# A change to a kernel

A Trainium2 kernel in Tile. Each change is traced through the code before it is run; then its result is given, and at the end why.

## The inputs

From the reference program:

~~~python
D_MODEL = 2048
BATCH = 1
SEQ = 256
DEPTH = 1
ATTN_HEADS = 16
ATTN_HEAD_DIM = D_MODEL // ATTN_HEADS
ATTN_WIDTH = ATTN_HEADS * ATTN_HEAD_DIM
DILATED_PATTERNS = ((128, 1), (512, 4), (2048, 16))
ATTN_BLOCK = 128
SSM_EXPAND = 2
SSM_INNER = SSM_EXPAND * D_MODEL
SSM_HEAD_DIM = 64
SSM_HEADS = SSM_INNER // SSM_HEAD_DIM
SSM_GROUPS = 8
SSM_STATE = 128
SSM_CONV = 4
SSM_CHUNK = 128
SSM_CONV_DIM = SSM_INNER + 2 * SSM_GROUPS * SSM_STATE
RMS_EPS = 1e-6
IN_SIZES = (ATTN_WIDTH, ATTN_WIDTH, ATTN_WIDTH, ATTN_WIDTH,
            SSM_INNER, SSM_CONV_DIM, SSM_HEADS, D_MODEL, D_MODEL)
N_IN = 4 * ATTN_WIDTH + SSM_INNER + SSM_CONV_DIM + SSM_HEADS + 2 * D_MODEL
kernel_name = 'hybrid_dilated_attn_ssd_block'
_drawn_inputs = setup_inputs
def setup_inputs(seed: int = 0) -> dict:
    key = jax.random.key(seed)
    ks = jax.random.split(key, 16)
    f32 = jnp.float32
    def dense(k, fan_in, fan_out):
        return jax.random.normal(k, (DEPTH, fan_in, fan_out), f32) * fan_in ** -0.5
    def gain(k, n):
        return 1.0 + 0.02 * jax.random.normal(k, (DEPTH, n), f32)
    x = jax.random.normal(ks[0], (BATCH, SEQ, D_MODEL), f32)
    norm_w = gain(ks[1], D_MODEL)
    w_in = dense(ks[2], D_MODEL, N_IN)
    conv_w = jax.random.normal(ks[3], (DEPTH, SSM_CONV, SSM_CONV_DIM), f32) * SSM_CONV ** -0.5
    conv_b = 0.01 * jax.random.normal(ks[4], (DEPTH, SSM_CONV_DIM), f32)
    u = jax.random.uniform(ks[5], (DEPTH, SSM_HEADS), f32)
    dt0 = jnp.exp(u * (math.log(0.1) - math.log(0.001)) + math.log(0.001))
    dt_bias = dt0 + jnp.log(-jnp.expm1(-dt0))
    a_log = jnp.log(jax.random.uniform(ks[6], (DEPTH, SSM_HEADS), f32, 1.0, 16.0))
    d_skip = gain(ks[7], SSM_HEADS)
    ssm_norm_w = gain(ks[8], SSM_INNER)
    w_attn_branch = dense(ks[9], ATTN_WIDTH, D_MODEL)
    w_ssm_branch = dense(ks[10], SSM_INNER, D_MODEL)
    w_out = dense(ks[11], D_MODEL, D_MODEL)
    final_norm_w = 1.0 + 0.02 * jax.random.normal(ks[12], (D_MODEL,), f32)
    return {'x': x, 'norm_w': norm_w, 'w_in': w_in, 'conv_w': conv_w, 'conv_b': conv_b,
            'dt_bias': dt_bias, 'a_log': a_log, 'd_skip': d_skip, 'ssm_norm_w': ssm_norm_w,
            'w_attn_branch': w_attn_branch, 'w_ssm_branch': w_ssm_branch, 'w_out': w_out,
            'final_norm_w': final_norm_w}
def setup_inputs(seed=0):
    import zlib
    import numpy as np
    out = dict(_drawn_inputs(seed))
    spreads = {}
    factors = {'norm_w': 3.446,
     'conv_b': 27.121,
     'd_skip': 64.0,
     'ssm_norm_w': 28.607,
     'final_norm_w': 8.424}
    for name, (base, spread) in spreads.items():
        noise = np.random.default_rng([zlib.crc32(name.encode()), seed]).standard_normal(out[name].shape)
        drawn = base * np.exp(spread * noise) if base else spread * noise
        out[name] = jnp.asarray(drawn.astype(out[name].dtype))
    for name, factor in factors.items():
        out[name] = (out[name] * factor).astype(out[name].dtype)
    return out
~~~

## The kernel

This version passes the check below.

~~~python
from contextlib import ExitStack
import numpy as np
import concourse.bass as bass
import concourse.tile as tile
from concourse import mybir
from concourse._compat import with_exitstack
F32 = mybir.dt.float32
F32R = mybir.dt.float32r
AF = mybir.ActivationFunctionType
ALU = mybir.AluOpType
PSUM = bass.MemoryType.PSUM
P = 128
S = 256
D = 2048
NH = 16
INNER = 4096
GROUPS = 8
SH = 64
EPS = 1e-6
KT = D // P
UNIT = 1024
UK = 8
UB = 2
SCALE = float(P) ** -0.5
N_RAW = 6
DT_LAG, CB_LAG, GT_LAG, TURN_LAG, Y_LAG, S_LAG = 2, 2, 1, 2, 3, 2
NEG = -1.0e30
OFF_Q, OFF_K, OFF_V, OFF_ZA = 0, D, 2 * D, 3 * D
OFF_ZS = 4 * D
OFF_X = OFF_ZS + INNER
OFF_B = OFF_X + INNER
OFF_C = OFF_B + GROUPS * P
OFF_DT = OFF_C + GROUPS * P
OFF_GA = OFF_DT + SH
OFF_GS = OFF_GA + D
def weight_plan():
    plan = []
    def cols(tag, src, off, n_kt):
        plan.append((tag, "a", src, off, n_kt, P))
    for g in range(GROUPS):
        cols(("B", g), "w_in", OFF_B + g * P, KT)
        cols(("C", g), "w_in", OFF_C + g * P, KT)
        if g == 0:
            plan.append((("dt", 0), "a", "w_in", OFF_DT, KT, SH))
        for t in range(4 * g, 4 * g + 4):
            cols(("xs", t), "w_in", OFF_X + t * P, KT)
            cols(("zs", t), "w_in", OFF_ZS + t * P, KT)
            if t % 2:
                cols(("gs", t // 2), "w_in", OFF_GS + (t // 2) * P, KT)
    for c in range(4):
        plan.append((("v", c), "b", "w_in", OFF_V + c * 512, KT, 512))
    for d in range(16):
        cols(("ssm", d), "w_ssm_branch", d * P, 2 * KT)
    for h in range(NH):
        cols(("q", h), "w_in", OFF_Q + h * P, KT)
        cols(("k", h), "w_in", OFF_K + h * P, KT)
        cols(("za", h), "w_in", OFF_ZA + h * P, KT)
    for d in range(16):
        cols(("ga", d), "w_in", OFF_GA + d * P, KT)
    for d in range(16):
        cols(("attn", d), "w_attn_branch", d * P, KT)
    for c in range(4):
        plan.append((("out", c), "b", "w_out", c * 512, KT, 512))
    return plan
PLAN = weight_plan()
FIRST = {}
N_UNITS = 0
for _tag, _form, _src, _off, _nkt, _w in PLAN:
    FIRST[_tag] = N_UNITS
    N_UNITS += _nkt * _w // UNIT
def lay_weights(mats):
    out = np.empty((N_UNITS, P, UNIT), np.float32)
    for tag, form, src, off, n_kt, w in PLAN:
        m = mats[src][:, off : off + w]
        uk = UNIT // w
        n = n_kt // uk
        out[FIRST[tag] : FIRST[tag] + n] = m.reshape(n, uk, P, w).transpose(0, 2, 1, 3).reshape(n, P, UNIT)
    return out
N_PK = 16 + 4 * 48 + 48 + 32 + 32 + 2
def lay_params(norm_w, conv_w, conv_b, ssm_norm_w, d_skip, dt_bias, a_log):
    pk = np.zeros((P, N_PK), np.float32)
    pk[:, 0:16] = norm_w.reshape(16, P).T
    pk[:, 16:208] = conv_w.reshape(4, 48, P).transpose(2, 0, 1).reshape(P, 192)
    pk[:, 208:256] = conv_b.reshape(48, P).T
    pk[:, 256:288] = ssm_norm_w.reshape(32, P).T
    pk[:64, 288:320] = d_skip.reshape(32, 2)[:, 0][None, :]
    pk[64:, 288:320] = d_skip.reshape(32, 2)[:, 1][None, :]
    pk[:SH, 320] = dt_bias
    pk[:SH, 321] = a_log
    return pk
N_CST = 384 * 3 + 128 * 3
def constants():
    i = np.arange(P)[:, None]
    j2 = np.arange(S)[None, :]
    cst = np.zeros((P, N_CST), np.float32)
    dist = np.concatenate([i - np.arange(P)[None, :], i + P - j2], axis=1)
    m1 = (dist >= 0) & (dist <= 128)
    m2 = (dist >= 0) & (dist % 4 == 0)
    m3 = (dist >= 0) & (dist % 16 == 0)
    count = m1.astype(np.float32) + m2 + m3
    cst[:, 0:384] = np.where(count > 0, -dist, NEG)
    cst[:, 384:768] = count
    tri = (i <= np.arange(P)[None, :]).astype(np.float32)
    cst[:, 768:896] = tri
    cst[:, 896:1024] = 1.0
    cst[:, 1024:1152] = tri
    cst[:, 1152:1280] = np.eye(P)
    cst[:, 1280:1408] = 1.0
    cst[127, 1408:1536] = 1.0
    return cst
@with_exitstack
def hybrid_block(ctx: ExitStack, tc: tile.TileContext, wall, xt, x, pk_d, cst_d, fw_d, out):
    nc = tc.nc
    ve, ac, gp, pe = nc.vector, nc.scalar, nc.gpsimd, nc.tensor
    cpool = ctx.enter_context(tc.tile_pool(name="const", bufs=1))
    stream = ctx.enter_context(tc.tile_pool(name="stream", bufs=4))
    ev = ctx.enter_context(tc.tile_pool(name="ev", bufs=2))
    big = ctx.enter_context(tc.tile_pool(name="big", bufs=1))
    dram = ctx.enter_context(tc.tile_pool(name="dram", bufs=1, space=bass.MemoryType.DRAM))
    ps = ctx.enter_context(tc.tile_pool(name="ps", bufs=1, space=PSUM))
    XT = big.tile([P, KT, 2 * S], F32R, name="XT", tag="xm")
    pk = cpool.tile([P, N_PK], F32, name="pk", tag="pk")
    cst = cpool.tile([P, N_CST], F32, name="cst", tag="cst")
    dist_c, count_c = cst[:, 0:384], cst[:, 384:768]
    mask3 = cst[:, 768:1152]
    ident = cst[:, 1152:1280]
    ones = cst[:, 1280:1408]
    sel = cst[:, 1408:1536]
    nw, dsk = pk[:, 256:288], pk[:, 288:320]
    half = cpool.tile([P, 2], F32, name="half", tag="half")
    gp.memset(half, -0.5)
    def bank(tag, bufs, name):
        return ps.tile([P, 512], F32, name=name, tag=tag, bufs=bufs)
    loaded = {}
    def load(n):
        loaded[n] = stream.tile([P, UNIT], F32, name=f"w{n}", tag="w", bufs=5)
        nc.sync.dma_start(loaded[n], wall[n])
    def unit(n, shape):
        if n not in loaded:
            load(n)
        w = loaded.pop(n)
        h = stream.tile([P, UNIT], F32R, name=f"h{n}", tag="h", bufs=3)
        ac.activation(h, w, AF.Copy)
        l = stream.tile([P, UNIT], F32R, name=f"l{n}", tag="l", bufs=3)
        ve.tensor_tensor(l, w, h.bitcast(F32), ALU.subtract)
        k, m = shape
        return h.rearrange("p (k m) -> p k m", k=k), l.rearrange("p (k m) -> p k m", k=k)
    def split(src, hi, lo, scale=1.0):
        ac.activation(hi, src, AF.Copy, scale=scale)
        if isinstance(scale, float):
            ve.tensor_tensor(lo, src, hi.bitcast(F32), ALU.subtract)
        else:
            ve.scalar_tensor_tensor(lo, src, scale, hi.bitcast(F32), ALU.mult, ALU.subtract)
    now = [0]
    due = []
    def after(ticks, f):
        due.append((now[0] + ticks, f))
    def tick(final=False):
        now[0] += 1
        while True:
            ready = [d for d in due if final or d[0] <= now[0]]
            if not ready:
                break
            d = min(ready, key=lambda e: e[0])
            due.remove(d)
            d[1]()
    def gemm_a(tag, xs_of, n_kt=KT, width=P):
        tick()
        name = f"{tag[0]}{tag[1]}"
        acc = bank("g", 4, f"ps_{name}")
        first = FIRST[tag]
        uk = UNIT // width
        for u in range(n_kt // uk):
            h, l = unit(first + u, (uk, width))
            for kk in range(uk):
                kt = u * uk + kk
                m = xs_of(kt)
                pe.matmul(acc[:width], h[:, kk, :], m, start=(kt == 0), stop=False)
                pe.matmul(acc[:width, S:], l[:, kk, :], m[:, :S], start=False, stop=(kt == n_kt - 1))
        return acc
    raw_left = [N_RAW]
    def project(tag, width=P):
        raw = raw_left[0] > 0
        raw_left[0] -= 1
        src = yT[0] if raw else XT
        return gemm_a(tag, lambda kt: src[:, kt, :], width=width), raw
    def evac(acc, out_ap, name, scale=1.0, raw=False):
        lo = ev.tile([P, S], F32, name=f"lo_{name}", tag="lo", bufs=2)
        ac.activation(lo, acc[:, S:], AF.Copy, scale=scale)
        if scale == 1.0:
            ve.tensor_tensor(out_ap, acc[:, :S], lo, ALU.add)
        else:
            ve.scalar_tensor_tensor(out_ap, acc[:, :S], scale, lo, ALU.mult, ALU.add)
        if raw:
            ve.tensor_tensor(out_ap, out_ap, rx, ALU.mult)
    def half_silu(h, out_ap, name):
        th = ev.tile([P, S], F32, name=f"th_{name}", tag="th", bufs=2)
        ac.activation(th, h, AF.Tanh)
        ve.scalar_tensor_tensor(out_ap, th, 1.0, h, ALU.add, ALU.mult)
    def gate(acc, out_ap, name, raw=False):
        h = ev.tile([P, S], F32, name=f"gh_{name}", tag="eh", bufs=2)
        evac(acc, h, name, raw=raw)
        ac.activation(h, h, AF.Tanh, scale=0.5)
        ve.tensor_scalar(out_ap, h, 0.5, 0.5, ALU.mult, ALU.add)
    def gemm_b(tag, xt_tile):
        name = f"{tag[0]}{tag[1]}"
        accs = [bank("g", 4, f"ps_{name}_{i}") for i in range(2)]
        first = FIRST[tag]
        for u in range(KT // UB):
            h, l = unit(first + u, (UB, 512))
            for kk in range(UB):
                kt = u * UB + kk
                for i in range(2):
                    xh = xt_tile[:, kt, i * P : (i + 1) * P]
                    xl = xt_tile[:, kt, S + i * P : S + (i + 1) * P]
                    pe.matmul(accs[i], xh, h[:, kk, :], start=(kt == 0), stop=False)
                    pe.matmul(accs[i], xh, l[:, kk, :], start=False, stop=False)
                    pe.matmul(accs[i], xl, h[:, kk, :], start=False, stop=(kt == KT - 1))
        return accs
    def rsqrt_rows(sqs, n, name):
        tot = bank("m1", 2, f"tot_{name}")
        for i in range(2):
            for j, sq in enumerate(sqs):
                pe.matmul(
                    tot[:, 2 * i : 2 * i + 2], sq[:, i * P : (i + 1) * P], ones[:, 0:2],
                    start=(j == 0), stop=(j == len(sqs) - 1),
                )
        var = ev.tile([P, 2], F32, name=f"var_{name}", tag="var", bufs=1)
        ve.tensor_scalar(var, tot[:, 0:4:2], 1.0 / n, EPS, ALU.mult, ALU.add)
        r = ev.tile([P, 2], F32, name=f"r_{name}", tag="rr", bufs=1)
        gp.tensor_tensor(r, var, half, ALU.pow)
        diag = ev.tile([P, S], F32, name=f"diag_{name}", tag="eh", bufs=2)
        rb = bank("m2", 2, f"rb_{name}")
        for i in range(2):
            ve.tensor_scalar(diag[:, i * P : (i + 1) * P], ident, r[:, i : i + 1], None, ALU.mult)
            pe.matmul(rb[:, i * P : (i + 1) * P], ones, diag[:, i * P : (i + 1) * P], start=True, stop=True)
        return rb
    early = big.tile([P, 28, S], F32, name="early", tag="yo1")
    xr, dts = early[:, :KT, :], early[:SH, KT:, :]
    yT = [big.tile([P, KT, 2 * S], F32R, name="yT0", tag="yo0")]
    rx = cpool.tile([P, S], F32, name="rx", tag="rx")
    nc.sync.dma_start(pk[:, :KT], pk_d[:, :KT])
    for c in range(4):
        cs = slice(4 * c, 4 * c + 4)
        nc.sync.dma_start(xr[:, cs, :], xt[:, cs, :])
        if c < 2:
            load(c)
        for kt in range(4 * c, 4 * c + 4):
            split(xr[:, kt], yT[0][:, kt, :S], yT[0][:, kt, S:], scale=pk[:, kt : kt + 1])
    nc.sync.dma_start(cst, cst_d)
    nc.sync.dma_start(pk[:, KT:], pk_d[:, KT:])
    sg_s = big.tile([P, 16, S], F32, name="sg_s", tag="sgs")
    for c in range(4):
        cs = slice(4 * c, 4 * c + 4)
        gp.tensor_tensor(sg_s[:, cs], xr[:, cs], xr[:, cs], ALU.mult)
    rb = rsqrt_rows([sg_s[:, kt] for kt in range(KT)], D, "x")
    ve.tensor_copy(rx, rb[:, :S])
    cw = cpool.tile([P, 240], F32, name="cw", tag="cw")
    ve.tensor_scalar(cw, pk[:, 16:256], 0.5, None, ALU.mult)
    def norm_x(c):
        cs = slice(4 * c, 4 * c + 4)
        gp.tensor_tensor(xr[:, cs], xr[:, cs], rx.unsqueeze(1).to_broadcast([P, 4, S]), ALU.mult)
        for kt in range(4 * c, 4 * c + 4):
            split(xr[:, kt], XT[:, kt, :S], XT[:, kt, S:], scale=pk[:, kt : kt + 1])
    for c in range(4):
        after(2 + c, lambda c=c: norm_x(c))
    ssq = cpool.tile([P, S], F32, name="ssq", tag="ssq")
    gp.memset(ssq, 0.0)
    dtT = cpool.tile([P, 2, SH], F32, name="dtT", tag="dtT")
    acT = cpool.tile([P, 2, SH], F32, name="acT", tag="acT")
    crT = cpool.tile([P, SH], F32, name="crT", tag="crT")
    acum_d = dram.tile([SH, S], F32, name="acum_d", tag="acum_d")
    with tc.tile_pool(name="ssm", bufs=2) as sp:
        def dt_chain(acc):
            used = []
            def tmp():
                used.append(0)
                return dts[:, len(used) - 1, :]
            raw, neg, e, z, s, pl, lo, dt, da, ac_t, one = (tmp() for _ in range(11))
            ac.activation(lo, acc[:SH, S:], AF.Copy)
            ve.tensor_tensor(raw, acc[:SH, :S], lo, ALU.add)
            ve.tensor_tensor(raw, raw, rx[:SH], ALU.mult)
            ve.tensor_scalar(raw, raw, pk[:SH, 320:321], None, ALU.add)
            ve.scalar_tensor_tensor(neg, raw, -1.0, raw, ALU.mult, ALU.max)
            ac.activation(e, neg, AF.Exp, scale=-1.0)
            ve.tensor_scalar(s, e, 2.0, None, ALU.add)
            ve.reciprocal(z, s)
            ve.tensor_tensor(z, z, e, ALU.mult)
            ve.tensor_tensor(s, z, z, ALU.mult)
            ve.tensor_scalar(pl, s, 1.0 / 17.0, None, ALU.mult)
            for n in (15, 13, 11, 9, 7, 5, 3):
                ve.scalar_tensor_tensor(pl, pl, 1.0 / n, s, ALU.add, ALU.mult)
            ve.scalar_tensor_tensor(pl, pl, 1.0, z, ALU.add, ALU.mult)
            ve.tensor_scalar(raw, raw, 0.0, None, ALU.max)
            ve.scalar_tensor_tensor(dt, pl, 2.0, raw, ALU.mult, ALU.add)
            a = cpool.tile([SH, 1], F32, name="a_neg", tag="a_neg")
            ac.activation(a, pk[:SH, 321:322], AF.Exp)
            ve.tensor_scalar(da, dt, a, -1.0, ALU.mult, ALU.mult)
            gp.memset(one, 1.0)
            for c in range(2):
                cs = slice(c * P, (c + 1) * P)
                ve.tensor_tensor_scan(ac_t[:, cs], one[:, cs], da[:, cs], 0.0, ALU.mult, ALU.add)
            nc.sync.dma_start(acum_d, ac_t)
            after(DT_LAG, lambda: dt_turn(dt, ac_t))
        def dt_turn(dt, ac_t):
            tp = bank("m1", 2, "dt_tp")
            for i, src in enumerate((dt, ac_t)):
                for c in range(2):
                    o = (2 * i + c) * SH
                    pe.transpose(tp[:, o : o + SH], src[:, c * P : (c + 1) * P], ident[:SH, :SH])
            ve.tensor_copy(dtT, tp[:, 0:128].rearrange("p (c h) -> p c h", c=2))
            ve.tensor_copy(acT, tp[:, 128:256].rearrange("p (c h) -> p c h", c=2))
            lastb = bank("m2", 2, "lastb")
            pe.matmul(lastb[:, :SH], sel, acT[:, 0], start=True, stop=True)
            ve.tensor_tensor(crT, acT[:, 0], lastb[:, :SH], ALU.subtract)
        def conv(proj, ct, out_ap, name):
            acc, late = proj
            raw = sp.tile([P, 260], F32, name=f"raw_{name}", tag="raw", bufs=2)
            gp.memset(raw[:, 0:4], 0.0)
            evac(acc, raw[:, 4:], name, raw=late)
            h = ev.tile([P, S], F32, name=f"cv_{name}", tag="eh", bufs=2)
            ac.activation(h, raw[:, 4:], AF.Identity, scale=cw[:, 144 + ct : 145 + ct], bias=cw[:, 192 + ct : 193 + ct])
            for k in range(3):
                ve.scalar_tensor_tensor(
                    h, raw[:, 1 + k : 1 + k + S], cw[:, 48 * k + ct : 48 * k + ct + 1], h, ALU.mult, ALU.add
                )
            half_silu(h, out_ap, name)
        def make_cb(g, bt, ct_, cb):
            p = bank("m1", 2, f"cbp{g}")
            pe.matmul(p[:, :S], bt[:, :P], ct_, start=True, stop=True)
            pe.matmul(p[:, S : S + P], bt[:, P:], ct_[:, P:], start=True, stop=True)
            ve.tensor_tensor(cb, p[:, :384], mask3, ALU.mult)
        def decays(t, cb, gt):
            acb = sp.tile([P, 2, S], F32, name=f"acb{t}", tag="acb", bufs=2)
            nc.sync.dma_start(acb, acum_d[2 * t : 2 * t + 2, :].partition_broadcast(P))
            for j in range(2):
                h = 2 * t + j
                for o, c, sc in ((0, 0, acT[:, 0]), (P, 1, crT), (2 * P, 1, acT[:, 1])):
                    ve.tensor_scalar(
                        gt[:, j, o : o + P], acb[:, j, c * P : (c + 1) * P], sc[:, h : h + 1], 0.0,
                        ALU.subtract, ALU.min,
                    )
            ac.activation(gt, gt, AF.Exp)
            gp.tensor_tensor(gt, gt, cb.unsqueeze(1).to_broadcast([P, 2, 384]), ALU.mult)
        def turn(t, xs, xdt):
            tp = bank("m1", 2, f"xtp{t}")
            for c in range(2):
                pe.transpose(tp[:, c * P : (c + 1) * P], xs[:, c * P : (c + 1) * P], ident)
            ve.tensor_tensor(
                xdt,
                tp[:, :S].rearrange("p (c j e) -> p c j e", c=2, j=2),
                dtT[:, :, 2 * t : 2 * t + 2].unsqueeze(3).to_broadcast([P, 2, 2, 64]),
                ALU.mult,
            )
        def scan(t, xs, zs, xdt, gt):
            yp = bank("m2", 2, f"yp{t}")
            for j in range(2):
                pe.matmul(yp[64 * j : 64 * j + 64, :S], xdt[:, 0, j, :], gt[:, j, :S], start=True, stop=False)
            for j in range(2):
                pe.matmul(yp[64 * j : 64 * j + 64, P:S], xdt[:, 1, j, :], gt[:, j, S:384], start=False, stop=True)
            y1 = sp.tile([P, S], F32, name=f"y1_{t}", tag="y1", bufs=2)
            ve.scalar_tensor_tensor(y1, xs, dsk[:, t : t + 1], yp[:, :S], ALU.mult, ALU.add)
            ve.tensor_tensor(y1, y1, zs, ALU.mult)
            y2 = sp.tile([P, S], F32, name=f"y2_{t}", tag="y2", bufs=1)
            gp.tensor_tensor(y2, y1, y1, ALU.mult)
            gp.tensor_tensor(ssq, ssq, y2, ALU.add)
            if t == 16:
                yT.append(big.tile([P, KT, 2 * S], F32R, name="yT1", tag="yo1"))
            dst = yT[t // 16]
            split(y1, dst[:, t % 16, :S], dst[:, t % 16, S:], scale=nw[:, t : t + 1])
        for g in range(GROUPS):
            bt = sp.tile([P, S], F32, name=f"bt{g}", tag="bt", bufs=2)
            ct_ = sp.tile([P, S], F32, name=f"ct{g}", tag="ct", bufs=2)
            cb = sp.tile([P, 384], F32, name=f"cb{g}", tag="cb", bufs=2)
            conv(project(("B", g)), 32 + g, bt, f"B{g}")
            conv(project(("C", g)), 40 + g, ct_, f"C{g}")
            after(CB_LAG, lambda a=(g, bt, ct_, cb): make_cb(*a))
            if g == 0:
                dt_chain(project(("dt", 0), SH)[0])
            for t in range(4 * g, 4 * g + 4):
                xs = sp.tile([P, S], F32, name=f"xs{t}", tag="xs", bufs=4)
                zs = sp.tile([P, S], F32, name=f"zs{t}", tag="zs", bufs=4)
                gt = sp.tile([P, 2, 384], F32, name=f"gt{t}", tag="gt", bufs=2)
                xdt = sp.tile([P, 2, 2, 64], F32, name=f"xdt{t}", tag="xdt", bufs=3)
                conv(project(("xs", t)), t, xs, f"x{t}")
                late = 2 if t == 0 else 0
                after(late + GT_LAG, lambda a=(t, cb, gt): decays(*a))
                after(late + TURN_LAG, lambda a=(t, xs, xdt): turn(*a))
                after(late + Y_LAG, lambda a=(t, xs, zs, xdt, gt): scan(*a))
                acc, late = project(("zs", t))
                zh = ev.tile([P, S], F32, name=f"zh{t}", tag="eh", bufs=2)
                evac(acc, zh, f"z{t}", scale=0.5, raw=late)
                half_silu(zh, zs, f"z{t}")
                if t % 2:
                    acc, late = project(("gs", t // 2))
                    gate(acc, sg_s[:, t // 2, :], f"gs{t // 2}", raw=late)
        tick(final=True)
    with tc.tile_pool(name="att", bufs=2) as ap:
        vt = ap.tile([P, 2, D], F32, name="vt", tag="vt", bufs=1)
        for c in range(4):
            accs = gemm_b(("v", c), XT)
            for i in range(2):
                ac.activation(vt[:, i, c * 512 : (c + 1) * 512], accs[i], AF.Copy)
        rb = rsqrt_rows([ssq], INNER, "y")
        rs = cpool.tile([P, S], F32, name="rs", tag="rx")
        ve.tensor_copy(rs, rb[:, :S])
        for d in range(16):
            gp.tensor_tensor(sg_s[:, d, :], sg_s[:, d, :], rs, ALU.mult)
        for d in range(16):
            acc = gemm_a(("ssm", d), lambda kt: yT[kt // 16][:, kt % 16, :], n_kt=2 * KT)
            h = ev.tile([P, S], F32, name=f"sh{d}", tag="eh", bufs=2)
            evac(acc, h, f"s{d}")
            ve.tensor_tensor(sg_s[:, d, :], sg_s[:, d, :], h, ALU.mult)
        oaT = big.tile([P, 16, 2 * S], F32R, name="oaT", tag="yo0")
        def scores(h, q, k, p):
            sps = bank("m1", 2, f"sps{h}")
            pe.matmul(sps[:, :P], q[:, :P], k[:, :P], start=True, stop=True)
            pe.matmul(sps[:, P:384], q[:, P:], k, start=True, stop=True)
            t = ap.tile([P, 384], F32, name=f"t{h}", tag="t", bufs=2)
            slope = 2.0 ** (-8.0 * (h + 1) / NH)
            ve.scalar_tensor_tensor(t, dist_c, slope / SCALE, sps[:, :384], ALU.mult, ALU.add)
            st = ap.tile([P, 8], F32, name=f"st{h}", tag="st", bufs=2)
            parts = ((0, P), (P, 384))
            for i, (a, b) in enumerate(parts):
                ve.tensor_reduce(st[:, i : i + 1], t[:, a:b], mybir.AxisListType.X, ALU.max)
            ve.tensor_scalar(st[:, 2:4], st[:, 0:2], -SCALE, None, ALU.mult)
            for i, (a, b) in enumerate(parts):
                ac.activation(p[:, a:b], t[:, a:b], AF.Exp, scale=SCALE, bias=st[:, 2 + i : 3 + i])
            for i, (a, b) in enumerate(parts):
                ve.scalar_tensor_tensor(
                    p[:, a:b], p[:, a:b], 1.0, count_c[:, a:b], ALU.mult, ALU.mult,
                    accum_out=st[:, 4 + i : 5 + i],
                )
            ve.reciprocal(st[:, 6:8], st[:, 4:6])
            for i, (a, b) in enumerate(parts):
                ve.tensor_scalar(p[:, a:b], p[:, a:b], st[:, 6 + i : 7 + i], None, ALU.mult)
        def turn_p(h, p, pT):
            tps = bank("m1", 2, f"ptp{h}")
            for i in range(3):
                pe.transpose(tps[:, i * P : (i + 1) * P], p[:, i * P : (i + 1) * P], ident)
            ac.activation(pT, tps[:, :384], AF.Copy)
        def mix(h, pT, za):
            ops = bank("m2", 2, f"ops{h}")
            hs = slice(h * P, (h + 1) * P)
            pe.matmul(ops[:, :S], vt[:, 0, hs], pT[:, :S], start=True, stop=False)
            pe.matmul(ops[:, P:S], vt[:, 1, hs], pT[:, S:384], start=False, stop=True)
            o = ap.tile([P, S], F32, name=f"o{h}", tag="o", bufs=2)
            ve.tensor_tensor(o, ops[:, :S], za, ALU.mult)
            split(o, oaT[:, h, :S], oaT[:, h, S:])
        for h in range(NH):
            q, k = (ap.tile([P, S], F32, name=f"{n}T{h}", tag=f"{n}T", bufs=2) for n in "qk")
            for n, d in (("q", q), ("k", k)):
                evac(project((n, h))[0], d, f"{n}{h}")
            p = ap.tile([P, 384], F32, name=f"p{h}", tag="p", bufs=2)
            pT = ap.tile([P, 384], F32, name=f"pT{h}", tag="pT", bufs=2)
            za = ap.tile([P, S], F32, name=f"za{h}", tag="za", bufs=3)
            after(S_LAG, lambda a=(h, q, k, p): scores(*a))
            after(S_LAG + 2, lambda a=(h, p, pT): turn_p(*a))
            after(S_LAG + 3, lambda a=(h, pT, za): mix(*a))
            zh = ev.tile([P, S], F32, name=f"zah{h}", tag="eh", bufs=2)
            evac(project(("za", h))[0], zh, f"za{h}", scale=0.5)
            half_silu(zh, za, f"za{h}")
        sg_a = big.tile([P, 16, S], F32, name="sg_a", tag="yo1")
        for d in range(16):
            gate(project(("ga", d))[0], sg_a[:, d, :], f"ga{d}")
        tick(final=True)
    with tc.tile_pool(name="fin", bufs=2) as fp:
        fin = fp.tile([P, 2, D], F32, name="fin", tag="fin", bufs=1)
        nc.sync.dma_start(fin, x.rearrange("(i p) d -> p i d", p=P))
        fw = fp.tile([P, D], F32, name="fw", tag="fw", bufs=1)
        nc.sync.dma_start(fw, fw_d.partition_broadcast(P))
        mT = big.tile([P, KT, 2 * S], F32R, name="mT", tag="xm")
        for d in range(16):
            acc = gemm_a(("attn", d), lambda kt: oaT[:, kt, :])
            h = ev.tile([P, S], F32, name=f"ah{d}", tag="eh", bufs=2)
            evac(acc, h, f"a{d}")
            ve.tensor_tensor(h, sg_a[:, d, :], h, ALU.mult)
            ve.tensor_tensor(h, sg_s[:, d, :], h, ALU.add)
            split(h, mT[:, d, :S], mT[:, d, S:])
        fs = fp.tile([P, 12], F32, name="fs", tag="fs", bufs=1)
        junk = fp.tile([P, 512], F32, name="junk", tag="junk", bufs=1)
        for c in range(4):
            accs = gemm_b(("out", c), mT)
            cs = slice(c * 512, (c + 1) * 512)
            for i in range(2):
                ve.tensor_tensor(fin[:, i, cs], fin[:, i, cs], accs[i], ALU.add)
                ac.activation(junk, fin[:, i, cs], AF.Square, accum_out=fs[:, 4 * i + c : 4 * i + c + 1])
                ve.tensor_tensor(fin[:, i, cs], fin[:, i, cs], fw[:, cs], ALU.mult)
        ve.tensor_reduce(fs[:, 8:10], fs[:, 0:8].rearrange("p (i c) -> p i c", i=2), mybir.AxisListType.X, ALU.add)
        ve.tensor_scalar(fs[:, 8:10], fs[:, 8:10], 1.0 / D, EPS, ALU.mult, ALU.add)
        gp.tensor_tensor(fs[:, 10:12], fs[:, 8:10], half, ALU.pow)
        for c in range(4):
            cs = slice(c * 512, (c + 1) * 512)
            ve.tensor_scalar(fin[:, 0, cs], fin[:, 0, cs], fs[:, 10:11], None, ALU.mult)
            ac.activation(fin[:, 1, cs], fin[:, 1, cs], AF.Copy, scale=fs[:, 11:12])
            for i in range(2):
                nc.sync.dma_start(out[i * P : (i + 1) * P, cs], fin[:, i, cs])
def kernel(x, norm_w, w_in, conv_w, conv_b, dt_bias, a_log, d_skip, ssm_norm_w,
           w_attn_branch, w_ssm_branch, w_out, final_norm_w):
    import concourse.bacc as bacc
    from concourse.bass_utils import run_bass_kernel_spmd
    x2 = np.ascontiguousarray(np.asarray(x)[0])
    mats = {
        "w_in": np.asarray(w_in)[0],
        "w_attn_branch": np.asarray(w_attn_branch)[0],
        "w_ssm_branch": np.asarray(w_ssm_branch)[0],
        "w_out": np.asarray(w_out)[0],
    }
    small = [np.asarray(a)[0] for a in (norm_w, conv_w, conv_b, ssm_norm_w, d_skip, dt_bias, a_log)]
    arrays = {
        "wall": lay_weights(mats),
        "xt": np.ascontiguousarray(x2.T.reshape(KT, P, S).transpose(1, 0, 2)),
        "x": x2,
        "pk": lay_params(*small),
        "cst": constants(),
        "fw": np.ascontiguousarray(np.asarray(final_norm_w)),
    }
    nc = bacc.Bacc("TRN2", target_bir_lowering=False, num_devices=1)
    args = [
        nc.dram_tensor(f"in_{n}", a.shape, mybir.dt.from_np(a.dtype), kind="ExternalInput").ap()
        for n, a in arrays.items()
    ]
    out = nc.dram_tensor("out_0", (S, D), F32, kind="ExternalOutput").ap()
    with tile.TileContext(nc) as tc:
        hybrid_block(tc, *args, out)
    r = run_bass_kernel_spmd(nc, [{f"in_{n}": a for n, a in arrays.items()}], core_ids=[0])
    return r.results[0]["out_0"].reshape(1, S, D)
~~~

## The check

Each version is built for the chip and then run in the instruction-level simulator with its race detector on. The run must end, and the outputs must be finite and agree with the reference within bounds. A version can fail by a data race, a semaphore race, a deadlock, NaN or inf, wrong values, a read of memory that it has not written, or a refusal by the build. The simulator fills memory that was never written with NaN and refuses most reads of bytes that still belong to an earlier tile. Tile gives a tile its slot at its first write; tiles of one tag take their slots in the order in which the code first writes them, while other ready work may be reordered; a deadlock over slots is found when the kernel is built.

## Change 1, to the kernel above

~~~diff
--- before.py
+++ after.py
@@ -23,7 +23,11 @@
 UB = 2
 SCALE = float(P) ** -0.5
 N_RAW = 6
-DT_LAG, CB_LAG, GT_LAG, TURN_LAG, Y_LAG, S_LAG = 2, 2, 1, 2, 3, 2
+HOLD = 3
+N_WARM = 5
+POOL_L = (1,)
+X_CUTS = ((0, 2), (2, 4), (4, 8), (8, 16))
+DT_LAG, CB_LAG, GT_LAG, TURN_LAG, Y_LAG, S_LAG = 2, 3, 2, 3, 4, 2
 NEG = -1.0e30
 OFF_Q, OFF_K, OFF_V, OFF_ZA = 0, D, 2 * D, 3 * D
 OFF_ZS = 4 * D
@@ -132,17 +136,22 @@
     def bank(tag, bufs, name):
         return ps.tile([P, 512], F32, name=name, tag=tag, bufs=bufs)
     loaded = {}
-    def load(n):
-        loaded[n] = stream.tile([P, UNIT], F32, name=f"w{n}", tag="w", bufs=5)
-        nc.sync.dma_start(loaded[n], wall[n])
+    def load(n, cuts=(0, UNIT)):
+        if n not in loaded:
+            loaded[n] = stream.tile([P, UNIT], F32, name=f"w{n}", tag="w", bufs=5)
+        for a, b in zip(cuts, cuts[1:]):
+            nc.sync.dma_start(loaded[n][:, a:b], wall[n, :, a:b])
     def unit(n, shape):
         if n not in loaded:
             load(n)
         w = loaded.pop(n)
         h = stream.tile([P, UNIT], F32R, name=f"h{n}", tag="h", bufs=3)
-        ac.activation(h, w, AF.Copy)
         l = stream.tile([P, UNIT], F32R, name=f"l{n}", tag="l", bufs=3)
-        ve.tensor_tensor(l, w, h.bitcast(F32), ALU.subtract)
+        cuts = (0, UNIT // 2, UNIT) if n == 0 else (0, UNIT)
+        for a, b in zip(cuts, cuts[1:]):
+            ac.activation(h[:, a:b], w[:, a:b], AF.Copy)
+            eng = gp if n in POOL_L else ve
+            eng.tensor_tensor(l[:, a:b], w[:, a:b], h[:, a:b].bitcast(F32), ALU.subtract)
         k, m = shape
         return h.rearrange("p (k m) -> p k m", k=k), l.rearrange("p (k m) -> p k m", k=k)
     def split(src, hi, lo, scale=1.0):
@@ -202,20 +211,25 @@
         evac(acc, h, name, raw=raw)
         ac.activation(h, h, AF.Tanh, scale=0.5)
         ve.tensor_scalar(out_ap, h, 0.5, 0.5, ALU.mult, ALU.add)
-    def gemm_b(tag, xt_tile):
+    def gemm_b(tag, xt_tile, hold=1):
         name = f"{tag[0]}{tag[1]}"
         accs = [bank("g", 4, f"ps_{name}_{i}") for i in range(2)]
         first = FIRST[tag]
-        for u in range(KT // UB):
-            h, l = unit(first + u, (UB, 512))
-            for kk in range(UB):
-                kt = u * UB + kk
-                for i in range(2):
-                    xh = xt_tile[:, kt, i * P : (i + 1) * P]
-                    xl = xt_tile[:, kt, S + i * P : S + (i + 1) * P]
-                    pe.matmul(accs[i], xh, h[:, kk, :], start=(kt == 0), stop=False)
-                    pe.matmul(accs[i], xh, l[:, kk, :], start=False, stop=False)
-                    pe.matmul(accs[i], xl, h[:, kk, :], start=False, stop=(kt == KT - 1))
+        n_u = KT // UB
+        runs = [[u] for u in range(n_u - hold)] + [list(range(n_u - hold, n_u))]
+        for us in runs:
+            hl = {u: unit(first + u, (UB, 512)) for u in us}
+            kts = [u * UB + kk for u in us for kk in range(UB)]
+            steps = [(kt, i) for kt in kts for i in range(2)]
+            if len(us) > 1:
+                steps.sort(key=lambda e: e[1])
+            for kt, i in steps:
+                h, l = (a[:, kt % UB, :] for a in hl[kt // UB])
+                xh = xt_tile[:, kt, i * P : (i + 1) * P]
+                xl = xt_tile[:, kt, S + i * P : S + (i + 1) * P]
+                pe.matmul(accs[i], xh, h, start=(kt == 0), stop=False)
+                pe.matmul(accs[i], xh, l, start=False, stop=False)
+                pe.matmul(accs[i], xl, h, start=False, stop=(kt == KT - 1))
         return accs
     def rsqrt_rows(sqs, n, name):
         tot = bank("m1", 2, f"tot_{name}")
@@ -239,13 +253,23 @@
     xr, dts = early[:, :KT, :], early[:SH, KT:, :]
     yT = [big.tile([P, KT, 2 * S], F32R, name="yT0", tag="yo0")]
     rx = cpool.tile([P, S], F32, name="rx", tag="rx")
+    a_neg = cpool.tile([SH, 1], F32, name="a_neg", tag="a_neg")
+    ac.activation(a_neg, half[:SH, 0:1], AF.Exp)
+    ssq = cpool.tile([P, S], F32, name="ssq", tag="ssq")
+    gp.memset(ssq, 0.0)
+    warm = bank("m2", 2, "warm")
+    for _ in range(N_WARM):
+        pe.matmul(warm[:, :S], ssq[:, :P], ssq, start=True, stop=True)
     nc.sync.dma_start(pk[:, :KT], pk_d[:, :KT])
-    for c in range(4):
-        cs = slice(4 * c, 4 * c + 4)
-        nc.sync.dma_start(xr[:, cs, :], xt[:, cs, :])
-        if c < 2:
-            load(c)
-        for kt in range(4 * c, 4 * c + 4):
+    for a, b in X_CUTS:
+        nc.sync.dma_start(xr[:, a:b, :], xt[:, a:b, :])
+        if a == 0:
+            load(0, (0, UNIT // 2))
+        elif a == 2:
+            load(0, (UNIT // 2, UNIT))
+        elif a == 4:
+            load(1)
+        for kt in range(a, b):
             split(xr[:, kt], yT[0][:, kt, :S], yT[0][:, kt, S:], scale=pk[:, kt : kt + 1])
     nc.sync.dma_start(cst, cst_d)
     nc.sync.dma_start(pk[:, KT:], pk_d[:, KT:])
@@ -253,10 +277,11 @@
     for c in range(4):
         cs = slice(4 * c, 4 * c + 4)
         gp.tensor_tensor(sg_s[:, cs], xr[:, cs], xr[:, cs], ALU.mult)
-    rb = rsqrt_rows([sg_s[:, kt] for kt in range(KT)], D, "x")
-    ve.tensor_copy(rx, rb[:, :S])
     cw = cpool.tile([P, 240], F32, name="cw", tag="cw")
-    ve.tensor_scalar(cw, pk[:, 16:256], 0.5, None, ALU.mult)
+    def find_rx():
+        rb = rsqrt_rows([sg_s[:, kt] for kt in range(KT)], D, "x")
+        ve.tensor_copy(rx, rb[:, :S])
+        ve.tensor_scalar(cw, pk[:, 16:256], 0.5, None, ALU.mult)
     def norm_x(c):
         cs = slice(4 * c, 4 * c + 4)
         gp.tensor_tensor(xr[:, cs], xr[:, cs], rx.unsqueeze(1).to_broadcast([P, 4, S]), ALU.mult)
@@ -264,8 +289,6 @@
             split(xr[:, kt], XT[:, kt, :S], XT[:, kt, S:], scale=pk[:, kt : kt + 1])
     for c in range(4):
         after(2 + c, lambda c=c: norm_x(c))
-    ssq = cpool.tile([P, S], F32, name="ssq", tag="ssq")
-    gp.memset(ssq, 0.0)
     dtT = cpool.tile([P, 2, SH], F32, name="dtT", tag="dtT")
     acT = cpool.tile([P, 2, SH], F32, name="acT", tag="acT")
     crT = cpool.tile([P, SH], F32, name="crT", tag="crT")
@@ -293,9 +316,8 @@
             ve.scalar_tensor_tensor(pl, pl, 1.0, z, ALU.add, ALU.mult)
             ve.tensor_scalar(raw, raw, 0.0, None, ALU.max)
             ve.scalar_tensor_tensor(dt, pl, 2.0, raw, ALU.mult, ALU.add)
-            a = cpool.tile([SH, 1], F32, name="a_neg", tag="a_neg")
-            ac.activation(a, pk[:SH, 321:322], AF.Exp)
-            ve.tensor_scalar(da, dt, a, -1.0, ALU.mult, ALU.mult)
+            ac.activation(a_neg, pk[:SH, 321:322], AF.Exp)
+            ve.tensor_scalar(da, dt, a_neg, -1.0, ALU.mult, ALU.mult)
             gp.memset(one, 1.0)
             for c in range(2):
                 cs = slice(c * P, (c + 1) * P)
@@ -372,7 +394,10 @@
             bt = sp.tile([P, S], F32, name=f"bt{g}", tag="bt", bufs=2)
             ct_ = sp.tile([P, S], F32, name=f"ct{g}", tag="ct", bufs=2)
             cb = sp.tile([P, 384], F32, name=f"cb{g}", tag="cb", bufs=2)
-            conv(project(("B", g)), 32 + g, bt, f"B{g}")
+            proj = project(("B", g))
+            if g == 0:
+                find_rx()
+            conv(proj, 32 + g, bt, f"B{g}")
             conv(project(("C", g)), 40 + g, ct_, f"C{g}")
             after(CB_LAG, lambda a=(g, bt, ct_, cb): make_cb(*a))
             if g == 0:
@@ -477,23 +502,30 @@
             ve.tensor_tensor(h, sg_a[:, d, :], h, ALU.mult)
             ve.tensor_tensor(h, sg_s[:, d, :], h, ALU.add)
             split(h, mT[:, d, :S], mT[:, d, S:])
-        fs = fp.tile([P, 12], F32, name="fs", tag="fs", bufs=1)
-        junk = fp.tile([P, 512], F32, name="junk", tag="junk", bufs=1)
+        fs = fp.tile([P, 2, 8], F32, name="fs", tag="fs", bufs=1)
         for c in range(4):
-            accs = gemm_b(("out", c), mT)
+            accs = gemm_b(("out", c), mT, hold=HOLD if c == 3 else 1)
             cs = slice(c * 512, (c + 1) * 512)
             for i in range(2):
+                f = fs[:, i]
                 ve.tensor_tensor(fin[:, i, cs], fin[:, i, cs], accs[i], ALU.add)
-                ac.activation(junk, fin[:, i, cs], AF.Square, accum_out=fs[:, 4 * i + c : 4 * i + c + 1])
+                jk = fp.tile([P, 512], F32, name=f"junk{c}{i}", tag="junk", bufs=2)
+                ac.activation(jk, fin[:, i, cs], AF.Square, accum_out=f[:, c : c + 1])
                 ve.tensor_tensor(fin[:, i, cs], fin[:, i, cs], fw[:, cs], ALU.mult)
-        ve.tensor_reduce(fs[:, 8:10], fs[:, 0:8].rearrange("p (i c) -> p i c", i=2), mybir.AxisListType.X, ALU.add)
-        ve.tensor_scalar(fs[:, 8:10], fs[:, 8:10], 1.0 / D, EPS, ALU.mult, ALU.add)
-        gp.tensor_tensor(fs[:, 10:12], fs[:, 8:10], half, ALU.pow)
-        for c in range(4):
-            cs = slice(c * 512, (c + 1) * 512)
-            ve.tensor_scalar(fin[:, 0, cs], fin[:, 0, cs], fs[:, 10:11], None, ALU.mult)
-            ac.activation(fin[:, 1, cs], fin[:, 1, cs], AF.Copy, scale=fs[:, 11:12])
-            for i in range(2):
+                if c == 2:
+                    ve.tensor_reduce(f[:, 4:5], f[:, 0:3], mybir.AxisListType.X, ALU.add)
+                    ve.tensor_scalar(f[:, 5:6], f[:, 4:5], 1.0 / D, EPS, ALU.mult, ALU.add)
+                if c == 3:
+                    ve.tensor_scalar(f[:, 6:7], f[:, 3:4], 1.0 / D, f[:, 5:6], ALU.mult, ALU.add)
+                    gp.tensor_tensor(f[:, 7:8], f[:, 6:7], half[:, 0:1], ALU.pow)
+        for i in range(2):
+            r = fs[:, i, 7:8]
+            for c in range(4):
+                cs = slice(c * 512, (c + 1) * 512)
+                if c % 2:
+                    ac.activation(fin[:, i, cs], fin[:, i, cs], AF.Copy, scale=r)
+                else:
+                    ve.tensor_scalar(fin[:, i, cs], fin[:, i, cs], r, None, ALU.mult)
                 nc.sync.dma_start(out[i * P : (i + 1) * P, cs], fin[:, i, cs])
 def kernel(x, norm_w, w_in, conv_w, conv_b, dt_bias, a_log, d_skip, ssm_norm_w,
            w_attn_branch, w_ssm_branch, w_out, final_norm_w):
~~~

### Trace

1. Hunks in order.
 - Constants: `CB_LAG, GT_LAG, TURN_LAG, Y_LAG` go from 2,1,2,3 to 3,2,3,4. `HOLD`, `N_WARM`, `POOL_L`, `X_CUTS` are new.
 - `load`: column cuts, repeated calls for one tile; tag "w".
 - `unit`: unit 0 is split in two halves; unit 1's `l` subtract moves to GpSimd; tags "h", "l".
 - `gemm_b`: the last `hold` units form one run sorted by `i`; two "g" banks.
 - Prologue: early `a_neg` Exp, `ssq` moved up, tile `warm` in "m2", x in four uneven pieces.
 - `find_rx`: the rx and `cw` computation is deferred until after the ("B", 0) GEMM.
 - `dt_chain`: uses the outer `a_neg`.
 - Tail: `fs` is `[P, 2, 8]`, "junk" has two slots, per-row-half statistics, and the final scaling is reordered.

2. Loads. `X_CUTS` = (0,2),(2,4),(4,8),(8,16) covers k-tiles 0 to 15 once. At a=0, `load(0, (0, UNIT // 2))` makes tile w0 and fills columns 0:512. At a=2, `if n not in loaded` keeps the same tile and columns 512:1024 arrive. At a=4, w1 is loaded whole. Does a later `unit(0)` reload? It finds n in `loaded` and pops it. Every other unit uses `cuts=(0, UNIT)`, which is `wall[n, :, 0:1024]`, the old transfer. All bytes of w0 are written before use, and Tile derives the waits.

3. `unit`. For n=0 the cuts are (0,512),(512,1024), and both `h` and `l` are covered. For n=1, `eng = gp` reads w (SBUF), `h.bitcast(F32)` (SBUF) and writes l (SBUF, F32R). Is that legal for GpSimd? The Trainium skill's GPSIMD page bars only PSUM and lists the elementwise tensor_tensor there as slower; no operand is in PSUM. The output carries the F32R type that the matmul wants, just as with VectorE. The skill does not say whether GpSimd writes F32R, so a small risk of a build refusal remains. Could a cycle arise? On the Pool queue come the memsets, four squares into `sg_s` (which need only xr DMAs), then l1. None waits for the B0 GEMM.

4. `gemm_b`. `n_u` = 8. With hold=1, runs are [0]..[6],[7], each of length one, and steps are (kt,0),(kt,1) as before. With hold=3 (c=3 only), runs are [0]..[4],[5,6,7]. In the last run `hl` holds three units, thus three "h" and three "l" slots, and both tags have `bufs=3`. Does the third allocation deadlock? The earlier holders of those slots are units 2, 3, 4, whose matmuls precede in the code and depend on none of units 5 to 7. kts are 10..15; the stable sort gives all i=0 then all i=1. `hl[kt // UB]` for kt=10 is unit 5, index 0; for kt=15 unit 7, index 1. `start` falls at kt=0 and `stop` at kt=15 for each `accs[i]`, each a whole 2 KiB bank, so a `start` never clears the other group. The sum is complete.

5. Warm-up. `half` is memset before `ac.activation(a_neg, half[:SH, 0:1], AF.Exp)`. `gp.memset(ssq, 0.0)` precedes the matmuls reading `ssq`. `warm` takes one of two "m2" banks and has no reader; its release then depends only on its writers, so `rb_x` and `lastb` can follow. PSUM stays 4+2+2 = 8 banks. Later `ssq` additions come after these reads as a tracked write-after-read. `a_neg` is overwritten in `dt_chain` by `ac.activation(a_neg, pk[:SH, 321:322], AF.Exp)` before da reads it.

6. `find_rx`. Who reads `rx` or `cw` first? `proj = project(("B", g))` runs only the GEMM; `find_rx()` follows, then `conv`, whose `evac(..., raw=late)` reads `rx` and whose activation reads `cw`. norm_x(0) is due at tick 2, the start of the C0 GEMM, after `find_rx`. `ident` and `ones` come from the `cst` DMA issued earlier. The squares in `sg_s` are first overwritten by the gs0 gate at tick 8. The "g" bank of B0 waits for nothing but its evacuation, and PE reaches the `tot` matmuls after B0. No cycle.

7. Ticks: B0=1, C0=2, dt=3, xs0=4, zs0=5, xs1=6, zs1=7, gs0=8, xs2=9, xs3=11, B1=14, C1=15, xs4=16, xs5=18, xs6=21, xs7=23, then a period of 12. Raw projections are ticks 1 to 6; norm_x finishes at tick 5, and the first XT user is tick 7.
 Can scan(0) overwrite `yT[0]` while raw GEMMs still follow? Its due tick is 4+2+4 = 10, after tick 6. It closes.
 dt_turn is due at 5; decays(0) at 8 and turn(0) at 9 come after it.

8. Is cb written before decays reads it? g=0: make_cb at 2+3 = 5, decays(0) at 8. g=1: make_cb at 15+3 = 18 and decays(4) at 16+2 = 18, a tie. `min` returns the first in list order, and make_cb was appended at tick 15, decays at 16, so make_cb is traced first. The same offset holds for each later group. For the drain, `tick(final=True)` still sorts by due tick.

9. Slots under longer lags. gt (2 slots): decays(2) at 11 follows scan(0) at 10; decays(3) at 13 follows scan(1) at 10; decays(4) at 18 follows scan(2) at 13; decays(6) at 23 follows scan(4) at 20. xs two tiles apart differ by 5 or 7 ticks against a write-to-read span of 2. xdt (3): written at +3, read at +4. xs and zs (4): scan at +4 (+6 for t=0) against reuse 12 ticks later. bt and ct (2): read by C+3, reused two groups later. cb: decays(7) at 25 precedes make_cb(2) at 30. zs is written at xs+1, before scan. yT1's first write at t=16 follows all uses of `early`. No wait points forward.

10. Tail. `f = fs[:, i]` is `[P, 8]`. Columns 0 to 3 get the four sums. At c=2, f4 = f0+f1+f2 and f5 = f4/D+EPS. At c=3, f6 = f3/D+f5, and f7 = f6^-0.5 with `half[:, 0:1]`. This equals the old variance. The `tensor_scalar` mixes an immediate and a `[P, 1]` pointer; the VectorE page allows either as a scalar operand, and both SBUF inputs start at partition 0. Square reads fin before the `fw` multiply. The last loops cover both i and all four c once, with `scale=r` written for that i. "junk" gains 2 KiB in the fin pool, about 28 KiB in all (fin 16, fw 8, junk 4), below the roughly 33 KiB ssm pool that existed on the same base, so the peak does not rise.

11. Weighing. No certain fault was met. The riskiest new access is the reading of `rx` and `cw` by the first conv, closed by `find_rx()` standing between `proj = project(("B", g))` and `conv(proj, ...)`; next is the cb tie at tick 18, closed by list order in `min`. The residual doubts are the F32R write on GpSimd and the unread `warm` tile. The forecast is a pass.

Verdict before the run: it passes the check (chance of passing: 89 in 100).

### Result

The version passed the check.

## Why change 1 passed

A near version read memory that it had not written, or went out of bounds:

~~~text
RuntimeError: Attempt to read data for sbuf tensor cb1_1081 (id: 169) accessed memory that's uninitialized
~~~

From that version to this one:

~~~diff
--- before.py
+++ after.py
@@ -28,5 +28,5 @@
 POOL_L = (1,)
 X_CUTS = ((0, 2), (2, 4), (4, 8), (8, 16))
-DT_LAG, CB_LAG, GT_LAG, TURN_LAG, Y_LAG, S_LAG = 2, 3, 1, 3, 4, 2
+DT_LAG, CB_LAG, GT_LAG, TURN_LAG, Y_LAG, S_LAG = 2, 3, 2, 3, 4, 2
 NEG = -1.0e30
 OFF_Q, OFF_K, OFF_V, OFF_ZA = 0, D, 2 * D, 3 * D
~~~

The place where it could most easily have broken is the new lag set. `make_cb` fills `cb` and must be traced before `decays` reads it.

For group 1, C1 is tick 15 and xs4 is tick 16. With `CB_LAG` 3 and `GT_LAG` 2, both calls fall due at tick 18. `min(ready, key=lambda e: e[0])` returns the first equal entry in list order. `make_cb` was appended at tick 15 and `decays(4)` at tick 16, so the write comes first. The kernel before the change had the same tie at tick 17, from lags 2 and 1.

The near version differs only in `GT_LAG` 1. Then `decays(4)` is due at tick 17, ahead of `make_cb` at 18, and `gp.tensor_tensor(gt, gt, cb...)` reads a `cb` that nothing has filled. The message names `cb1`. Group 0 escapes: the dt projection puts one more tick between C0 and xs0, and `late = 2` adds two, so `decays(0)` is due at tick 7, after `make_cb` at tick 5.

The rule comes from the code: a deferred reader must be due no earlier than its writer, and after it in the list when the ticks are equal. The message confirms the failing case.

The trace in hindsight. The forecast was right. Step 8 decided it: the tie at tick 18, resolved by list order, is the line the near version crosses.



The pass settles, for build and simulator, two points that rested on a guess: GpSimd writing F32R in step 3, and release of the unread `warm` bank in step 5. On a chip they are not run.

To carry over. When a change alters deferral lags, compute the due tick of each writer and its first reader for every group, including groups without the special `late` offset, and check the tie-break where the ticks are equal.
